# A change to a kernel

A Trainium2 kernel in raw Bass. Each change is traced through the code before it is run; then its result is given, and at the end why.

## The inputs

From the reference program:

~~~python
D_MODEL = 1024
BATCH = 1
SEQ = 512
DEPTH = 1
CHUNK = 64
QBLK = 128
N_HEADS_A = 4
HEAD_DIM_A = 64
V_DIM_A = 2 * HEAD_DIM_A
ATTN_WIDTH = N_HEADS_A * V_DIM_A
CONV_WIDTH = D_MODEL // 2
CONV_K = 31
N_REL_BUCKETS = 32
REL_MAX_DIST = 128
N_GROUPS = 8
EXPERTS_PER_GROUP = 8
N_EXPERTS = N_GROUPS * EXPERTS_PER_GROUP
TOP_K = 2
D_EXPERT = D_MODEL // 2
MOE_BLK = 128
EPS = 1e-6
Q_COLS = N_HEADS_A * 2 * HEAD_DIM_A
K_COLS = N_HEADS_A * 2 * HEAD_DIM_A
V_COLS = ATTN_WIDTH
GLU_COLS = 2 * CONV_WIDTH
GATE_COLS = 2 * D_MODEL
IN_COLS = Q_COLS + K_COLS + V_COLS + GLU_COLS + GATE_COLS
kernel_name = "hybrid_diffattn_conformer_hmoe_block"
_drawn_inputs = setup_inputs
def setup_inputs(seed: int = 0) -> dict:
    key = jax.random.key(seed)
    ks = jax.random.split(key, 26)
    def nrm(k, shape, scale):
        return jax.random.normal(k, shape, jnp.float32) * scale
    L, D = DEPTH, D_MODEL
    return {
        "x": nrm(ks[0], (BATCH, SEQ, D), 1.0),
        "w_in": nrm(ks[1], (L, D, IN_COLS), D ** -0.5),
        "lambda_q1": nrm(ks[2], (L, HEAD_DIM_A), 0.1),
        "lambda_k1": nrm(ks[3], (L, HEAD_DIM_A), 0.1),
        "lambda_q2": nrm(ks[4], (L, HEAD_DIM_A), 0.1),
        "lambda_k2": nrm(ks[5], (L, HEAD_DIM_A), 0.1),
        "g_subln": 1.0 + nrm(ks[6], (L, V_DIM_A), 0.02),
        "rel_bias": nrm(ks[7], (N_REL_BUCKETS, N_HEADS_A), 0.2),
        "w_attn_up": nrm(ks[8], (L, ATTN_WIDTH, D), ATTN_WIDTH ** -0.5),
        "w_dw": nrm(ks[9], (L, CONV_K, CONV_WIDTH), CONV_K ** -0.5),
        "b_dw": nrm(ks[10], (L, CONV_WIDTH), 0.02),
        "g_conv_ln": 1.0 + nrm(ks[11], (L, CONV_WIDTH), 0.02),
        "b_conv_ln": nrm(ks[12], (L, CONV_WIDTH), 0.02),
        "w_conv_pw2": nrm(ks[13], (L, CONV_WIDTH, D), CONV_WIDTH ** -0.5),
        "b_conv_pw2": nrm(ks[14], (L, D), 0.02),
        "w_out": nrm(ks[15], (L, D, D), D ** -0.5),
        "g_mix": 1.0 + nrm(ks[16], (L, D), 0.02),
        "g_ffn": 1.0 + nrm(ks[17], (L, D), 0.02),
        "w_router_group": nrm(ks[18], (L, D, N_GROUPS), D ** -0.5),
        "b_router_group": nrm(ks[19], (L, N_GROUPS), 0.01),
        "w_router_expert": nrm(ks[20], (L, D, N_EXPERTS), D ** -0.5),
        "b_router_expert": nrm(ks[21], (L, N_EXPERTS), 0.01),
        "w_exp_gate": nrm(ks[22], (L, N_EXPERTS, D, D_EXPERT), D ** -0.5),
        "w_exp_up": nrm(ks[23], (L, N_EXPERTS, D, D_EXPERT), D ** -0.5),
        "w_exp_down": nrm(ks[24], (L, N_EXPERTS, D_EXPERT, D), D_EXPERT ** -0.5),
        "g_final": 1.0 + nrm(ks[25], (D,), 0.02),
    }
def setup_inputs(seed=0):
    import zlib
    import numpy as np
    out = dict(_drawn_inputs(seed))
    spreads = {}
    factors = {'g_subln': 10.534,
     'g_conv_ln': 13.082,
     'b_conv_ln': 13.62,
     'b_conv_pw2': 10.194,
     'b_router_group': 25.118,
     'b_router_expert': 30.363,
     'g_final': 7.924,
     'lambda_k2': 2.728,
     'g_ffn': 5.582}
    for name, (base, spread) in spreads.items():
        noise = np.random.default_rng([zlib.crc32(name.encode()), seed]).standard_normal(out[name].shape)
        drawn = base * np.exp(spread * noise) if base else spread * noise
        out[name] = __import__('jax').numpy.asarray(drawn.astype(out[name].dtype))
    for name, factor in factors.items():
        out[name] = (out[name] * factor).astype(out[name].dtype)
    return out
~~~

## The kernel

This version passes the check below. Parts that the changes do not touch are left out, as marked.

~~~python
import math
from contextlib import ExitStack
import numpy as np
import concourse.bass as bass
from concourse import mybir
F32 = mybir.dt.float32
I32 = mybir.dt.int32
U32 = mybir.dt.uint32
F32R = mybir.dt.float32r
ALU = mybir.AluOpType
ACT = mybir.ActivationFunctionType
X = mybir.AxisListType.X
P = 128
SEQ, D = 512, 1024
T = SEQ // P
KD = D // P
CHUNK = 64
HEADS, HD, VD = 4, 64, 128
CW = 512
KC = CW // P
TAPS = 31
EARLY = (18, 10, 5)
BUCKETS, MAX_DIST = 32, 128
GROUPS, EPG = 8, 8
NE = GROUPS * EPG
DE = 512
BLK = 32
NG = P // BLK
NBUF = 3
LEAD = NBUF
STATIC = 4096.0
MAXPOS = 162
ROUNDS = MAXPOS // NBUF
HEAVY = 21
SPACED = 8
# ... lines 36 to 42 stand in the diff
NEG = -3.0e38
FAR = 1.0e6
NBANK = 3
KEEP_BUSY = 7
VEC_ROWS = [("g_mix", KD), ("b_pw2", KD), ("b_dw", KC), ("g_ln", KC), ("b_ln", KC), ("g_sub", 1)]
VEC, NVEC = {}, 0
for _n, _r in VEC_ROWS:
    VEC[_n] = NVEC
    NVEC += _r
CONST = {}
_at = 0
for _n, _w in [("ident", P), ("ones", P), ("pos", BLK), ("slot", 1), ("bucket", 5 * P), ("before", P), ("block", MAXPOS),
               ("flip", P), ("lane8", EPG), ("mask", P), ("turn", MAXPOS), ("class_before", NE), ("class_of", NBUF),
               ("class", 1), ("base", 1), ("expert", 1), ("blocks_min", 1), ("movable", 1), ("tie_row", NE), ("tie", 1),
               ("opposite", 1), ("pos_static", BLK)]:
    CONST[_n] = (_at, _w)
    _at += _w
NCONST = _at
def places():
    taken, free = [], list(range(NE - NBUF))
    for i in range(HEAVY):
        x, d, n = 0.0, 1, i
        while n:
            d *= 2
            x += n % 2 / d
            n //= 2
        c = (0, 1, 2, 2, 1, 0)[i % 6]
        at = min((q for q in free if q % NBUF == c), key=lambda q: (abs(q // NBUF - (2 + 16 * x)), q))
        taken.append(at)
        free.remove(at)
    return taken + free
def constants():
    c = np.zeros((P, NCONST), np.float32)
    def put(name, value):
        a, w = CONST[name]
        value = np.asarray(value, np.float32)
        c[:value.shape[0], a:a + w] = value
    p = np.arange(P)[:, None]
    put("ident", np.eye(P))
    put("flip", np.eye(P)[::-1])
    put("before", p < np.arange(P)[None])
    put("ones", np.ones((P, P)))
    put("pos", np.tile(np.arange(BLK), (P, 1)))
    put("slot", p % BLK - BLK * LEAD)
    put("block", np.tile(np.arange(MAXPOS), (P, 1)))
    pos, rank = np.arange(MAXPOS), np.arange(NE)
    at = np.concatenate([places(), np.arange(NBUF)])
    moving = rank < NE - NBUF
    cls = at[:, None] % NBUF
    turn = np.where(moving, at // NBUF, -1)[:, None]
    put("turn", np.where(pos[None] % NBUF == cls, pos[None] // NBUF, -1))
# ... lines 94 to 106 left out
    put("pos_static", np.tile(STATIC + np.arange(BLK), (P, 1)))
    put("lane8", np.tile(np.arange(EPG), (P, 1)))
    put("mask", np.where(np.arange(P)[None] // CHUNK > p // CHUNK, NEG, 0.0))
    rel = np.arange(5 * P) - (SEQ - 1)
# ... lines 111 to 173 left out
def block_kernel(nc, a, out):
# ... lines 175 to 177 left out
    with ExitStack() as ctx:
# ... lines 179 to 186 left out
        def sem(name):
            return ctx.enter_context(nc.semaphore(name))
        consts = sb("consts", [P, NCONST])
        x, x_r = overlaid("x", [P, T, D])
        h2_sb, hT = overlaid("hT", [P, KD, SEQ])
# ... lines 192 to 204 left out
        late = sb("late", [P, LATE])
        v_sb = work[:, 0:2048].rearrange("p (t n) -> p t n", n=CW)
        conv = work[:, 2048:4096].rearrange("p (c s) -> p c s", s=SEQ)
        strip = work[:, 4096:6144].rearrange("p (h s) -> p h s", s=SEQ)
        pad = work[:, 6144:6144 + KC * (SEQ + TAPS - 1)].rearrange("p (c s) -> p c s", s=SEQ + TAPS - 1)
        g_ffn = sb("g_ffn", [P, D])
        small = sb("small", [P, 512])
        taps_row = late[0:TAPS, 0:512]
        lam_in = late[:, 512:768].rearrange("p (j d) -> p j d", d=HD)
        osq_junk = late[:, 768:1024].rearrange("p (b s) -> p b s", b=2)
        sq2 = late[:, 1024:2048].rearrange("p (b s) -> p b s", b=2)
        ln = late[:, 2048:2560]
        rows29 = late[0:NVEC, 2560:2688]
# ... lines 218 to 228 left out
        ring_r = ring_half_r[:, :, :, :].rearrange("p (r a) b c -> p r (a b) c", r=NRING)
        dense = dense_half[:, :, :, :].rearrange("p a b c -> p (a b c)")
        dense_r = dense_half_r[:, :, :, :].rearrange("p a b c -> p (a b c)")
        gates = dense[:, 0:16 * SEQ].rearrange("p (m s) -> p m s", s=SEQ)
        w_high = {name: ring_r[:, 2, :, :] for name in CHUNKS[:9]}
        w_high["v"] = dense_r[:, 8 * SEQ:16 * SEQ].rearrange("p (c n) -> p c n", n=NW)
        def high_of(n):
            at = (n % 4) * P
            return w_high[PIECES[n][0]][:, :, at:at + P]
        qT = dense[:, 16 * SEQ:20 * SEQ].rearrange("p (m s) -> p m s", s=SEQ)
        kT = dense[:, 20 * SEQ:24 * SEQ].rearrange("p (m s) -> p m s", s=SEQ)
        w_low = {name: ring_r[:, PLACE[name], :, :] for name in CHUNKS[:9]}
        hT_low = x_r[:, :, :].rearrange("p t d -> p (t d)").rearrange("p (c s) -> p c s", s=SEQ)
        xn = dense[:, 0:T * D].rearrange("p (t d) -> p t d", t=T)
        sig_b = scratch[:, 0:2048].rearrange("p (m s) -> p m s", s=SEQ)
        e_sb = scratch[:, 0:1024].rearrange("p (b s) -> p b s", b=2)
        a_sb = scratch[:, 2048:3072].rearrange("p (b s) -> p b s", b=2)
        aT = scratch[:, 3072:4096].rearrange("p (b s) -> p b s", b=2)
        o_raw = work[:, 6144:6144 + HEADS * T * VD].rearrange("p (s v) -> p s v", v=VD)
        gates_r = dense_r[:, 0:16 * SEQ].rearrange("p (m s) -> p m s", s=SEQ)
        w_o1 = dense[:, 16 * SEQ:24 * SEQ].rearrange("p (c n) -> p c n", n=NW)
        w_o1_low = dense_r[:, 16 * SEQ:24 * SEQ].rearrange("p (c n) -> p c n", n=NW)
        u_hi = work_r[:, 4096:6144].rearrange("p (c s) -> p c s", s=SEQ)
        u_lo = work_r[:, 0:2048].rearrange("p (c s) -> p c s", s=SEQ)
        oT_hi, oT_lo = hT[:, 0:HEADS, :], hT[:, HEADS:2 * HEADS, :]
        wide_high = {"pw2": x_r[:, :, :], "up": scratch_r[:, :].rearrange("p (c n) -> p c n", c=KC)}
        wide_low = {name: ring_r[:, PLACE[name], :, :].rearrange("p (c h) n -> p c (h n)", c=KC) for name in ("pw2", "up")}
        def out_high(half, c, n=1):
            at = ((2048, 6144), (0, 4096))[half][c // 4] + c % 4 * NW
            return work_r[:, at:at + n * NW].rearrange("p (c n) -> p c n", n=NW)
        def out_weights(half):
            return w_o1 if half else ring[:, PLACE["o0"], :, :]
        def out_low(half):
            return w_o1_low if half else ring_r[:, PLACE["o0"], :, :]
        h2 = h2_sb[:, :, :].rearrange("p c s -> p (c s)").rearrange("p (t d) -> p t d", t=T)
        late_at = [0]
        def working(n):
            late_at[0] += n
            assert late_at[0] <= LATE
            return late[:, late_at[0] - n:late_at[0]]
        onehot2 = working(2 * T * BLK).rearrange("p (t k s) -> p t k s", t=T, k=2)
        onehots = [working(T * BLK).rearrange("p (t s) -> p t s", t=T) for _ in range(NBUF)]
        rows_sb = working(QCOLS)
        hTb = working(QCOLS)
        gsig, act, actT = working(P), working(P), working(P)
        y_sb = [working(QCOLS) for _ in range(NBUF)]
        w_rows = [router_w[:, 0:SEQ], g_ffn[:, 0:SEQ], g_ffn[:, SEQ:2 * SEQ]]
        g_fin = weights[:, 0, 0:2, :].rearrange("p a n -> p (a n)")
        BUCKET = CONST["bucket"][0]
        NTABLE = MAXPOS + 3 * NE + 2
        w_list = consts[:, BUCKET + NTABLE:BUCKET + NTABLE + 2 * SEQ].rearrange("p (k s) -> p k s", k=2)
# ... lines 280 to 286 stand in the diff
            if len(shape) == 2:
                view = view.rearrange("p (a b) -> p a b", b=shape[1])
            if len(shape) == 3:
                view = view.rearrange("p (a b c) -> p a b c", b=shape[1], c=shape[2])
            return view
        def late_temp(*shape, rows=P):
            return split_view(working(math.prod(shape))[0:rows], shape)
        NR = GROUPS + NE
        logits = split_view(g_ffn[:, 0:T * NR], (T, NR))
        sel = late_temp(T, GROUPS, EPG)
        hot_e = [split_view(onehot2.rearrange("p t k s -> p (t k s)"), (T, NE)), split_view(w_rows[2][:, 0:T * NE], (T, NE))]
        hot_sum = split_view(y_sb[1], (T, NE))
        hot_c = split_view(w_rows[2][:, T * NE:2 * T * NE], (T, NE))
        own, first_b = late_temp(MAXPOS, rows=NE), late_temp(P, rows=NE)
        row_key, cmp, perm, perm_t = (late_temp(NE, rows=NE) for _ in range(4))
        order_cmp, load_hot, nblk_b = (late_temp(NE, rows=NE) for _ in range(3))
        pair_a, ps_s, pair_b, pair_c = (ps(name, [P, 2, 512]) for name in ("pair_a", "scores", "pair_b", "pair_c"))
        bank = [pair_a[:, 0, :], pair_a[:, 1, :], pair_b[:, 0, :]]
        ps_t, ps_o, ps_oT = pair_b[:, 1, :], pair_c[:, 0, :], pair_c[:, 1, :]
        e1_inverse = ps_s[:, 0, 0:1]
        ln_rstd = ps_oT
        conv_sum = [ps_s[:, 0, :], ps_s[:, 1, :], ps_t[:, :], ps_o[:, :]]
        ps_gu, ps_actT = bank[0], bank[0][:, 2 * P:]
        ps_rows, ps_hTb = bank[1], bank[1][:, QCOLS:]
        ps_y, ps_second = ps_s[:, 0, :], ps_s[:, 1, :]
        ps_d, ps_w = pair_b, pair_c
        ps_tables, ps_ranks, ps_loads = ps_oT, ps_o, ps_t[:, 2 * P:]
        ps_add = [bank[2], ps_t, ps_o, ps_oT]
        ps_last = [bank[0], bank[1], ps_y, ps_second]
        pairs = [pair_a, ps_s, pair_b, pair_c]
        def xT_bank(n):
            return (pair_a, pair_b)[n // 2 % 2][:, n % 2, :]
        def add_rows(n):
            return x[:, :, n * P:(n + 1) * P]
        in_const, in_const2, in_small, in_bcast = sem("in_const"), sem("in_const2"), sem("in_small"), sem("in_bcast")
        in_x = [sem(f"in_x{t}") for t in range(T)]
        in_ring = [sem(f"in_ring{i}") for i in range(NRING)]
        in_router = sem("in_router")
        bias_out, in_strip = sem("bias_out"), sem("in_strip")
        tile_done = sem("tile_done")
        bank_out = [sem(f"bank_out{i}") for i in range(NBANK)]
        link_v = sem("link_v")
        link_s = sem("link_s")
        x_sq, x_rms, xn_ready = sem("x_sq"), sem("x_rms"), sem("xn_ready")
        x_sq_s, table_set = sem("x_sq_s"), sem("table_set")
        eps_set, conv_step, var_step = sem("eps_set"), sem("conv_step"), sem("var_step")
        vec_ready, hT_high = sem("vec_ready"), sem("hT_high")
        high_s, high_g, w_split = sem("high_s"), sem("high_g"), sem("w_split")
        u_high, u_low, oT_high = sem("u_high"), sem("u_low"), sem("oT_high")
        pw2_high, pw2_low, up_high, up_low = sem("pw2_high"), sem("pw2_low"), sem("up_high"), sem("up_low")
        out_w_high, out_w_low = sem("out_w_high"), sem("out_w_low")
        m_high, in_o1 = sem("m_high"), sem("in_o1")
        rb_done, rb_ready = sem("rb_done"), sem("rb_ready")
        lam_sum, lam_exp = sem("lam_sum"), sem("lam_exp")
        pad_zero = sem("pad_zero")
        scores_done = sem("scores_done")
        max_ready, exp_ready = sem("max_ready"), sem("exp_ready")
        a_ready, aT_done, aT_ready = sem("a_ready"), sem("aT_done"), sem("aT_ready")
        o_done, o_copied, o_sq = sem("o_done"), sem("o_copied"), sem("o_sq")
        o_mean, o_rms, on_ready = sem("o_mean"), sem("o_rms"), sem("on_ready")
        xc_ready, sq_ready = sem("xc_ready"), sem("sq_ready")
        ln_ready, u_ready = sem("ln_ready"), sem("u_ready")
        gate_ready, merged = sem("gate_ready"), sem("merged")
        x2_sq, x2_rms = sem("x2_sq"), sem("x2_rms")
        h2_ready = sem("h2_ready")
        logits_done, g_exp_in, g_exp = sem("logits_done"), sem("g_exp_in"), sem("g_exp")
        e_exp_in, e_exp = sem("e_exp_in"), sem("e_exp")
        hot_ready, count_done, rank_done = sem("hot_ready"), sem("count_done"), sem("rank_done")
        ranks_in, ranked = sem("ranks_in"), sem("ranked")
        nblk_ready, turns_done = sem("nblk_ready"), sem("turns_done")
        first_ready, first_done = sem("first_ready"), sem("first_done")
        tables_in, tables_done = sem("tables_in"), sem("tables_done")
        xT_done, xT_ready = sem("xT_done"), sem("xT_ready")
        d_spread, d_done, w_spread, w_done, list_ready = (sem("d_spread"), sem("d_done"), sem("w_spread"), sem("w_done"),
                                                          sem("list_ready"))
        w_ready, loop_w = sem("w_ready"), sem("loop_w")
        sums_begun, sums_done, sums_added = sem("sums_begun"), sem("sums_done"), sem("sums_added")
        in_w = [sem(f"in_w{i}") for i in range(3)]
        gu_done, down_done = sem("gu_done"), sem("down_done")
        hot_b, rows_done, rows_ready = sem("hot_b"), sem("rows_done"), sem("rows_ready")
        hTb_done, hTb_ready = sem("hTb_done"), sem("hTb_ready")
        gsig_ready, act_ready = sem("gsig_ready"), sem("act_ready")
        actT_done, actT_ready = sem("actT_done"), sem("actT_ready")
        y_ready = sem("y_ready")
        listed, place_free = sem("listed"), sem("place_free")
        loop_v = sem("loop_v")
        in_gfin = sem("in_gfin")
        z_ready, z_sq, z_rms, fin_ready, out_done = sem("z_ready"), sem("z_sq"), sem("z_rms"), sem("fin_ready"), sem("out_done")
        col = [0]
        def cols(n):
            col[0] += n
            assert col[0] <= 512
            return small[:, col[0] - n:col[0]]
        ssq, rms, rstd = cols(T), cols(T), cols(T)
        lam_dot, lam_e, neg_lam, gsub = cols(2), cols(2), cols(1), cols(1)
        nmax, esum, eratio = cols(4), cols(2 * HEADS * T), cols(2)
        osq, orms, orstd, esum_rec = cols(HEADS * T), cols(HEADS * T), cols(HEADS * T), cols(HEADS * T)
        ssq2, rms2, rstd2 = cols(T), cols(T), cols(T)
        ssq3, rms3, rstd3 = cols(T), cols(T), cols(T)
        wts = cols(2 * T)
        dest = cols(2 * T)
        def small_temp(*shape, rows=P):
            return split_view(cols(math.prod(shape))[0:rows], shape)
        static_at = small_temp(T, NBUF)
        g_e, hot_g, hot_1, hot_2, le = (small_temp(T, EPG) for _ in range(5))
        gbest, code, m1, m2, d_e, gden, eden = (small_temp(T) for _ in range(7))
        ekey, rank_e, eblk, expert_r, blocks, used = (small_temp(1, rows=NE) for _ in range(6))
        unused, first_pos, turn_lo, turn_hi, rounds, own_turns = (small_temp(1, rows=NE) for _ in range(6))
        load_no, load_next, free_after = (small_temp(1, rows=NE) for _ in range(3))
        own_hot, ecmp = small_temp(NBUF, rows=NE), small_temp(SEQ // BLK, rows=NE)
        first_of, rank_of, steps_of, pos_of, slot_of = (small_temp(2 * T) for _ in range(5))
        steps = hot_c.rearrange("p t e -> p (t e)")[:, 0:2 * T * (SEQ // BLK)].rearrange("p (j n) -> p j n", j=2 * T)
        tables = consts[0:1, BUCKET:BUCKET + NTABLE].bitcast(I32)
        loads_at = tables[:, 0:MAXPOS]
        expert_at, base_at, free_at = (tables[:, MAXPOS + n * NE:MAXPOS + (n + 1) * NE] for n in range(3))
        rounds_i, loads_i = (tables[:, MAXPOS + 3 * NE + n:MAXPOS + 3 * NE + n + 1] for n in range(2))
        eps_col = small[:, 511:512]
        w_in = ap("w_in")[0].rearrange("(c p) n -> p c n", p=P)
        OQ, OK, OV, OG = 0, 512, 1024, 1536
        chunk_src = {
            "glu_b": w_in[:, :, OG + CW:OG + 2 * CW], "glu_a": w_in[:, :, OG:OG + CW],
            "q": w_in[:, :, OQ:OQ + NW], "k": w_in[:, :, OK:OK + NW], "v": w_in[:, :, OV:OV + NW],
        }
        for j in range(4):
            at = OG + 2 * CW + j * NW
            chunk_src[f"g{j}"] = w_in[:, :, at:at + NW]
        w_out = ap("w_out")[0].rearrange("(c p) n -> p c n", p=P)
        chunk_src["o0"] = w_out[:, :, 0:NW]
        def static_expert(n):
            return slice(NE - 1 - n, NE - n)
# ... lines 417 to 438 left out
        def _(sp):
# ... lines 440 to 506 left out
            def load_values(n):
                e = sp.value_load(expert_at[0:1, bass.ds(n, 1)], min_val=0, max_val=NE - 1)
                base = sp.value_load(base_at[0:1, bass.ds(n, 1)], min_val=0, max_val=6 * (NBUF - 1))
                free = sp.value_load(free_at[0:1, bass.ds(n, 1)], min_val=1, max_val=MAXPOS)
                return bass.ds(e, 1), base, free
            def load_gate_up(n, e, base, free):
                sp.wait_ge(in_w[0], 16 * n)
                sp.wait_ge(gu_done, free)
                sp.sem_inc(place_free, 1)
# ... lines 516 to 522 left out
            n_loads = sp.value_load(loads_i, min_val=NBUF + 1, max_val=NE)
            with sp.Fori(NBUF, n_loads) as n:
# ... lines 525 to 527 left out
            n_rounds = sp.value_load(rounds_i, min_val=3, max_val=ROUNDS)
            sp.wait_ge(gu_done, NBUF * n_rounds)
# ... lines 530 to 535 left out
        def _(pool):
            pool.memset(pad[:, :, 0:TAPS - 1], 0.0).then_inc(pad_zero, 1)
            def split(n):
                name, j = PIECES[n]
                raw = chunk(name)[:, :, j * P:(j + 1) * P]
                high = high_of(n)
                if n < BY_SCALAR:
                    pool.wait_ge(high_s, n + 1)
                else:
                    chunk_ready(pool, name)
                    tile_ready(pool, *place_user(n))
                    pool.tensor_copy(high, raw).then_inc(high_g, 1)
                    pool.wait_ge(high_g, n + 1 - BY_SCALAR)
                pool.tensor_tensor(w_low[name][:, :, j * P:(j + 1) * P], raw, high.bitcast(F32), ALU.subtract).then_inc(w_split, 1)
            for n in range(len(PIECES)):
                split(n)
                if n == 2:
                    pool.wait_ge(rb_ready, 2)
                    pool.dma_start(bias_dram, scratch[0:HEADS, 0:5 * P]).then_inc(bias_out, 16)
                if n == 3:
                    pool.wait_ge(bias_out, 16)
                    for h in range(HEADS):
                        row = bias_dram[h, 0:SEQ]
                        pool.dma_start(strip[:, h, :],
                                       bass.AP(tensor=row.tensor, offset=row.offset, ap=[[1, P], [1, SEQ]]))\
                            .then_inc(in_strip, 16)
            def u_part(c):
                pool.wait_ge(u_high, c + 1)
                pool.tensor_tensor(u_lo[:, c, :], conv[:, c, :], u_hi[:, c, :].bitcast(F32), ALU.subtract).then_inc(u_low, 1)
            def wide_part(name, j, high, n, low):
                pool.wait_ge(high, n)
                at = slice(j * P, (j + 1) * P)
                pool.tensor_tensor(wide_low[name][:, :, at], chunk(name)[:, :, at], wide_high[name][:, :, at].bitcast(F32),
                                   ALU.subtract).then_inc(low, 1)
            def out_part(q):
                half, c = q // 4, q % 4 * 2
                pool.wait_ge(out_w_high, q + 1)
                pool.tensor_tensor(out_low(half)[:, c:c + 2, :], out_weights(half)[:, c:c + 2, :],
                                   out_high(half, c, 2).bitcast(F32), ALU.subtract).then_inc(out_w_low, 1)
            pool.wait_ge(on_ready, STEPS)
            for c in range(KC):
                u_part(c)
            for m in range(2):
                wide_part("pw2", m + 2, pw2_high, m + 1, pw2_low)
                wide_part("up", m, up_high, m + 1, up_low)
            for m in range(KD):
                if m + 4 < KD:
                    wide_part("pw2", m + 4, pw2_high, m + 3, pw2_low)
                if m + 2 < KD:
                    wide_part("up", m + 2, up_high, m + 3, up_low)
                if m < 4:
# ... lines 587 to 592 stand in the diff
            def link(ins):
                n_link[0] += 1
                ins.then_inc(link_s, 1)
                act_e.wait_ge(link_s, n_link[0])
            act_e.dma_start(consts[:, 0:P], ap("consts")[:, 0:P]).then_inc(in_const, 16)
            act_e.wait_ge(eps_set, 1)
            act_e.activation(rms[:, 0:1], eps_col, ACT.Sqrt, bias=eps_col).then_inc(table_set, 1)
            act_e.wait_ge(table_set, 1)
            for t in range(T):
                if t % 2 == 0:
                    act_e.wait_ge(in_x[t + 1], 16)
                    act_e.activation(xn[:, t + 1, :], x[:, t + 1, :], ACT.Square, scale=D ** -0.5,
                                     accum_out=ssq[:, t + 1:t + 2]).then_inc(x_sq_s, 1)
                    act_e.wait_ge(x_sq, t // 2 + 1)
                else:
                    act_e.wait_ge(x_sq_s, t // 2 + 1)
                act_e.activation(rms[:, t:t + 1], ssq[:, t:t + 1], ACT.Sqrt, bias=eps_col).then_inc(x_rms, 1)
            def copy_bias():
                act_e.wait_ge(rb_done, 1)
                act_e.activation(scratch[0:HEADS, 0:512], ps_s[0:HEADS, 0, :], ACT.Copy).then_inc(rb_ready, 1)
                act_e.activation(scratch[0:HEADS, 512:640], ps_s[0:HEADS, 1, 0:P], ACT.Copy).then_inc(rb_ready, 1)
            def high_part(n):
                name, j = PIECES[n]
                chunk_ready(act_e, name)
                if place_user(n):
                    tile_ready(act_e, *place_user(n))
                act_e.activation(high_of(n), chunk(name)[:, :, j * P:(j + 1) * P], ACT.Copy).then_inc(high_s, 1)
            act_e.wait_ge(vec_ready, 1)
            for c in range(KD):
                tile_ready(act_e, "xT", c)
                act_e.activation(hT[:, c, :], bank_of("xT", c)[:, :], ACT.Copy,
                                 scale=vec[:, VEC["g_mix"] + c:VEC["g_mix"] + c + 1]).then_inc(hT_high, 1)
                if c == 2:
                    high_part(0)
            high_part(1)
            copy_bias()
            for n in range(2, 4):
                high_part(n)
            act_e.wait_ge(bias_out, 16)
            for n, (name, m) in enumerate(GLU):
                if name == "glu_b":
                    tile_ready(act_e, "glu_b", m)
                    act_e.activation(sig_b[:, m, :], bank_of("glu_b", m)[:, :], ACT.Sigmoid)\
                        .then_inc(copied("glu_b", m), 1)
                high_part(4 + n)
            act_e.wait_ge(lam_sum, 2)
            act_e.activation(lam_e, lam_dot, ACT.Exp).then_inc(lam_exp, 1)
            for m in range(HEADS):
                tile_ready(act_e, "q", m)
                act_e.activation(qT[:, m, :], bank_of("q", m)[:, :], ACT.Copy, scale=HD ** -0.5)\
                    .then_inc(copied("q", m), 1)
# ... lines 644 to 797 left out
            for done, banks, rows in ((d_done, ps_d, d_list), (w_done, ps_w, w_list)):
                for k in range(2):
                    act_e.wait_ge(done, k + 1)
                    act_e.activation(rows[:, k, :], banks[:, k, :], ACT.Copy).then_inc(list_ready, 1)
            position(2, 2)
            act_e.wait_ge(listed, 1)
            n_rounds = act_e.value_load(rounds_i, min_val=3, max_val=ROUNDS)
            with act_e.Fori(1, n_rounds) as r:
# ... lines 806 to 814 left out
        def _(dve):
# ... lines 816 to 850 left out
            def conv_products(group):
                for k, c in group:
                    if k:
                        dst = conv[:, c, :] if k == TAPS - 1 else conv_sum[c]
                        dve.wait_ge(conv_step, CONV_AT[k - 1, c] + 1)
                        dve.scalar_tensor_tensor(out=dst, in0=pad[:, c, k:k + SEQ], scalar=taps[:, c, k:k + 1],
                                                 in1=conv_sum[c], op0=ALU.mult, op1=ALU.add).then_inc(conv_step, 1)
                    else:
                        tile_out(dve, "glu_a", c)
                        dve.tensor_scalar(conv_sum[c], pad[:, c, 0:SEQ], taps[:, c, 0:1],
# ... lines 861 to 883 left out
            def add_bias(s):
# ... lines 885 to 887 left out
                link(dve.tensor_tensor(
                    ps_s[:, :, 0:n], ps_s[:, :, 0:n],
                    strip[:, h, SEQ - n:SEQ].unsqueeze(1).to_broadcast([P, 2, n]), ALU.add))
# ... lines 891 to 994 left out
            def first_max(values, best, code, hot):
                link(dve.tensor_reduce(best, values, X, ALU.max))
                link(dve.tensor_tensor(hot, values, over(best, EPG), ALU.is_equal))
                link(dve.scalar_tensor_tensor(out=hot, in0=hot, scalar=-float(EPG), in1=lane8, op0=ALU.mult, op1=ALU.add))
                link(dve.tensor_reduce(code, hot, X, ALU.min))
                link(dve.tensor_tensor(hot, hot, over(code, EPG), ALU.is_equal))
# ... lines 1001 to 1015 left out
            pos8 = const("pos").unsqueeze(1).to_broadcast([P, 2 * T, BLK])
            pos4 = const("pos").unsqueeze(1).to_broadcast([P, T, BLK])
# ... lines 1018 to 1023 left out
            def static_onehot(p):
                pos = const("pos_static").unsqueeze(1).to_broadcast([P, T, BLK])
                dve.tensor_tensor(onehots[p], over(static_at[:, :, NBUF - 1 - p], BLK), pos,
                                  ALU.is_equal).then_inc(hot_b, 1)
            def rank_experts():
# ... lines 1029 to 1033 left out
                link(dve.tensor_scalar(perm, numbers[:, 0:NE], rank_e, None, ALU.is_equal))
                link(dve.tensor_scalar(ecmp, numbers[:, 0:SEQ // BLK], float(BLK), ps_t[0:NE, 0:1], ALU.mult, ALU.is_lt))
                dve.tensor_reduce(eblk, ecmp, X, ALU.add).then_inc(ranks_in, 1)
            def count_turns():
# ... lines 1038 to 1040 left out
                link(dve.tensor_scalar(perm_t, ps_tables[0:NE, 128:128 + NE], const("opposite", NE), None, ALU.is_equal))
                link(dve.tensor_copy(expert_r, ps_tables[0:NE, 17:18]))
                dve.tensor_scalar(nblk_b, ones_e[:, 0:NE], blocks, None, ALU.mult).then_inc(nblk_ready, 1)
            def place_turns():
# ... lines 1045 to 1052 left out
                link(dve.tensor_scalar(first_pos, turn_lo, float(NBUF), const("class", NE), ALU.mult, ALU.add))
                link(dve.tensor_tensor(first_pos, first_pos, unused, ALU.add))
                dve.tensor_scalar(first_b, ones_e, first_pos, None, ALU.mult).then_inc(first_ready, 1)
            def list_loads():
                turn = const("turn", NE)
                link(dve.tensor_scalar(own, turn, turn_hi, None, ALU.is_ge))
                link(dve.scalar_tensor_tensor(out=own, in0=turn, scalar=turn_lo, in1=own, op0=ALU.is_ge, op1=ALU.subtract))
                link(dve.tensor_scalar(free_after, first_pos, float(1 - NBUF), None, ALU.add))
                dve.wait_ge(first_done, 1)
                link(dve.tensor_scalar(order_cmp, ps_tables[0:NE, 192:192 + NE], first_pos, None, ALU.is_lt))
                link(dve.tensor_reduce(load_no, order_cmp, X, ALU.add))
                link(dve.tensor_scalar(load_next, load_no, 1.0, None, ALU.add))
                dve.tensor_scalar(load_hot, numbers[:, 0:NE], load_no, used, ALU.is_equal, ALU.mult).then_inc(tables_in, 1)
            def take_loads():
                dve.wait_ge(tables_done, 1)
                link(dve.tensor_copy(tables[:, MAXPOS:MAXPOS + 3 * NE + 2], ps_tables[0:1, 256:256 + 3 * NE + 2]))
                link(dve.tensor_scalar(loads_at, ps_loads[0:1, 0:MAXPOS], 1.0, None, ALU.max))
                dve.engine_nop().then_inc(listed, 1)
            def place_rows():
                for k in range(2):
                    link(dve.tensor_tensor(hot_c, hot_e[k], ranks, ALU.mult))
                    link(dve.tensor_reduce(rank_of.rearrange("p (t k) -> p t k", k=2)[:, :, k], hot_c, X, ALU.add))
                    link(dve.tensor_tensor(hot_c, hot_e[k],
                                           ps_tables[:, 64:64 + NE].unsqueeze(1).to_broadcast([P, T, NE]), ALU.mult))
                    link(dve.tensor_reduce(first_of.rearrange("p (t k) -> p t k", k=2)[:, :, k], hot_c, X, ALU.add))
                link(dve.tensor_scalar(slot_of, rank_of, 1.0 / BLK, None, ALU.mult))
                link(dve.tensor_tensor(steps, over(slot_of, SEQ // BLK),
                                       const("block")[:, 0:SEQ // BLK].unsqueeze(1).to_broadcast([P, 2 * T, SEQ // BLK]),
                                       ALU.is_ge))
                link(dve.tensor_reduce(steps_of, steps, X, ALU.add))
                link(dve.tensor_scalar(steps_of, steps_of, -1.0, None, ALU.add))
                link(dve.scalar_tensor_tensor(out=pos_of, in0=steps_of, scalar=float(NBUF), in1=first_of,
                                              op0=ALU.mult, op1=ALU.add))
                link(dve.scalar_tensor_tensor(out=slot_of, in0=steps_of, scalar=-float(BLK), in1=rank_of,
                                              op0=ALU.mult, op1=ALU.add))
                link(dve.scalar_tensor_tensor(out=dest, in0=pos_of, scalar=float(BLK), in1=slot_of,
                                              op0=ALU.mult, op1=ALU.add))
                dve.tensor_scalar(dest, dest, -float(BLK * LEAD), None, ALU.add).then_inc(loop_v, 1)
            w_tk = wts.rearrange("p (t k) -> p t k", k=2)
            def weigh_choices():
                dve.wait_ge(g_exp, 1)
                link(dve.tensor_reduce(gden, g_e, X, ALU.add))
                dve.wait_ge(e_exp, 1)
                link(dve.tensor_scalar(eden, d_e, 1.0, None, ALU.add))
                link(dve.tensor_tensor(eden, eden, gden, ALU.mult))
                link(dve.reciprocal(w_tk[:, :, 0], eden))
                link(dve.tensor_tensor(w_tk[:, :, 1], w_tk[:, :, 0], d_e, ALU.mult))
            def spread(rows, values, made):
                for k in range(2):
                    one = values.rearrange("p (t k) -> p t k", k=2)[:, :, k]
                    dve.tensor_tensor(rows[:, k, :].rearrange("p (t s) -> p t s", t=T), over(one, P),
                                      ident.unsqueeze(1).to_broadcast([P, T, P]), ALU.mult).then_inc(made, 1)
            hot_k = onehot2.rearrange("p t k s -> p (t k) s")
            def next_onehot(c, n):
                dve.wait_ge(loop_v, 2 * n + 1)
                dve.wait_ge(hot_b, n + LEAD)
                dve.tensor_tensor(hot_k, over(dest, BLK), pos8, ALU.is_equal).then_inc(loop_v, 1)
# ... lines 1110 to 1125 stand in the diff
                    rows = add_rows(2 * g + half)
                    ins = dve.tensor_tensor(rows, rows, banks[g].rearrange("p (t s) -> p t s", t=T), ALU.add)
                ins.then_inc(sums_added, 1)
            def gate_and_up(p):
                dve.wait_ge(gsig_ready, p + 1)
                dve.tensor_tensor(act, gsig, ps_gu[:, P:2 * P], ALU.mult).then_inc(act_ready, 1)
            dve.wait_ge(rank_done, 1)
            static_places()
            static_onehot(0)
            rank_experts()
            static_onehot(1)
            count_turns()
            static_onehot(2)
            place_turns()
            gate_and_up(0)
            list_loads()
            take_loads()
            place_rows()
            gate_and_up(1)
            dve.wait_ge(loop_v, 1)
            spread(d_list, dest, d_spread)
            dve.wait_ge(d_spread, 2)
            next_onehot(0, 0)
            weigh_choices()
# ... lines 1150 to 1160 stand in the diff
            with dve.Fori(1, n_rounds) as r:
                for c in range(NBUF):
                    p = NBUF * r + c
                    gate_and_up(p)
                    next_onehot((c + 2) % NBUF, p - 1)
# ... lines 1166 to 1172 stand in the diff
                dve.wait_ge(z_rms, t + 1)
                link(dve.reciprocal(rstd3[:, t:t + 1], rms3[:, t:t + 1]))
                dve.scalar_tensor_tensor(out=x[:, t, :], in0=pairs[t][:, :, :].rearrange("p a n -> p (a n)"),
                                         scalar=rstd3[:, t:t + 1], in1=g_fin,
                                         op0=ALU.mult, op1=ALU.mult).then_inc(fin_ready, 1)
            dve.wait_ge(in_gfin, 16)
            for t in range(T):
                final_norm(t)
        @block.tensor
        def _(pe):
            mm = pe.matmul
            def open_tile(kind, m):
                n = AT[kind, m]
                if n >= NBANK:
                    pe.wait_ge(bank_out[n % NBANK], n // NBANK)
                return bank[n % NBANK]
            def split_columns(kind, m, n):
                dst = open_tile(kind, m)
                name, j = PIECES[n]
                low, high = w_low[name][:, :, j * P:(j + 1) * P], high_of(n)
                passes = [(high, hT), (low, hT), (high, hT_low)]
                if n:
                    pe.wait_ge(w_split, n + 1)
                else:
                    pe.wait_ge(high_s, 1)
                for i, (w, rows) in enumerate(passes):
                    if n == 0 and i == 1:
                        pe.wait_ge(w_split, 1)
                    for c in range(KD):
                        if n == 0 and i == 0:
                            pe.wait_ge(hT_high, c + 1)
                        if n == 0 and i == 2:
                            tile_out(pe, "xT", c)
                        last = mm(dst[:, :], w[:, c, :], rows[:, c, :],
                                  start=i + c == 0, stop=i == 2 and c == KD - 1)
                last.then_inc(tile_done, 1)
            pe.wait_ge(in_const, 16)
            pe.wait_ge(in_small, 16 * (len(VEC_ROWS) + 2))
            dst = open_tile("vec", 0)
            pe.transpose(dst[:, 0:NVEC], rows29, ident[0:NVEC, 0:NVEC])
            for c in range(KC):
                last = pe.transpose(dst[:, P + 32 * c:P + 32 * c + TAPS], taps_row[:, c * P:(c + 1) * P],
                                    ident[0:TAPS, 0:TAPS])
            last.then_inc(tile_done, 1)
            def bias_rows():
                pe.wait_ge(in_const2, 16)
                at, w = CONST["bucket"]
                mm(ps_s[0:HEADS, 0, :], rb_sb[:, :], consts[0:BUCKETS, at:at + SEQ], start=True, stop=True)
                mm(ps_s[0:HEADS, 1, 0:P], rb_sb[:, :], consts[0:BUCKETS, at + SEQ:at + w], start=True, stop=True)\
                    .then_inc(rb_done, 1)
            first = [open_tile("xT", c) for c in range(2)]
# ... lines 1224 to 1403 left out
            def gather(p, c):
                pe.wait_ge(hot_b, p + 1)
                for t in range(T):
                    for g in range(NG):
                        last = mm(ps_rows[g * BLK:(g + 1) * BLK, 0:QCOLS], onehots[c][:, t, :],
# ... lines 1409 to 1415 left out
            def gate_up(p, c, loads):
# ... lines 1417 to 1419 left out
                for r in range(KD):
                    rows = hTb[:, r % 2 * P + r // 2 * BLK:r % 2 * P + (r // 2 + 1) * BLK]
                    at = 6 * c + r // 4
                    for g in range(NG):
                        cols = slice(g // 2 * 256 + g % 2, g // 2 * 256 + 256, 2)
                        last = mm(ps_gu[g * BLK:(g + 1) * BLK, 0:2 * P].rearrange("p (a n) -> p a n", a=2),
# ... lines 1426 to 1430 left out
            def down(p, c, loads):
                pe.wait_ge(actT_ready, p + 1)
                pe.wait_ge(in_w[2], 16 * loads)
                for k in range(NG):
                    for g in range(NG):
                        last = mm(ps_y[g * BLK:(g + 1) * BLK, 0:QCOLS], actT[:, k * BLK:(k + 1) * BLK],
# ... lines 1437 to 1460 left out
            def spread_rows():
                for spread, done, banks, rows in ((d_spread, d_done, ps_d, d_list), (w_spread, w_done, ps_w, w_list)):
# ... lines 1463 to 1465 left out
            def sum_experts(half, banks):
                for j in range(NBUF):
                    for g in range(NG):
                        rows = slice(g * BLK, (g + 1) * BLK)
                        last = mm(banks[g], y_sb[j][rows, half * P:(half + 1) * P], w_rows[j][rows, :],
                                  start=j == 0, stop=j == NBUF - 1)
                last.then_inc(sums_done, 1)
            def sum_round(n, half, banks):
                if half == 0:
                    pe.wait_ge(y_ready, NBUF * n)
                    pe.wait_ge(w_ready, NBUF * n + 1)
                pe.wait_ge(sums_added, 2 * n + half)
                pe.sem_inc(sums_begun, 1)
# ... lines 1479 to 1496 left out
            for p in range(LEAD):
                lead(p)
            pe.wait_ge(listed, 1)
            pe.wait_ge(list_ready, 4)
            pe.sem_inc(sums_done, 1)
            n_rounds = pe.value_load(rounds_i, min_val=3, max_val=ROUNDS)
            with pe.Fori(1, n_rounds) as r:
                for c in range(NBUF):
                    p = NBUF * r + c
                    loads = pe.value_load(loads_at[0:1, bass.ds(p, 1)], min_val=1, max_val=NE)
# ... lines 1507 to 1515 left out
            sum_round(n_rounds, 0, ps_add)
            sum_experts(1, ps_last)
            for t in range(T):
                pe.wait_ge(sums_added, 2 * n_rounds + 2)
# ... lines 1520 to 1525 left out
def kernel(**inputs):
# ... lines 1527 to 1535 left out
    a["consts"] = nc.dram_tensor("in_consts", (P, NCONST), F32, kind="ExternalInput").ap()
    out = nc.dram_tensor("out_0", (1, SEQ, D), F32, kind="ExternalOutput").ap()
# ... lines 1538 to 1540 left out
~~~

## The check

Each version is built for the chip and then run in the instruction-level simulator with its race detector on. The run must end, and the outputs must be finite and agree with the reference within bounds. A version can fail by a data race, a semaphore race, a deadlock, NaN or inf, wrong values, a read of memory that it has not written, or a refusal by the build. The simulator fills memory that was never written with NaN and refuses most reads of bytes that still belong to an earlier tile. The race detector takes semaphore waits and drains, with what follows from them, as order. Queue order serves between TensorE's matmuls and transposes, except in the row-tile case below; on another engine it does not order a compute instruction's write after an earlier compute instruction's read, whatever the distance. It also counts as data races, when nothing orders them, two engines on one PSUM bank and 32-partition quadrant, reads included; two matmuls from different row tiles of one tiling mode into one bank and quadrant; and two Pool instructions in which different Q7 cores both read or both write the same 16 partitions, the cores being counted from each operand's start partition. A wait on an engine's compute instruction covers its earlier compute instructions. Most reads of SBUF or PSUM bytes last written under another tensor's name are refused, padding included.

## Change 1, to the kernel above

~~~diff
--- before.py
+++ after.py
@@ -36,7 +36,7 @@
 QCOLS = D // NG
 UNUSED = 4096.0
 WORK = 6144 + KC * (SEQ + TAPS - 1)
-LATE = 3700
+LATE = 3850
 NW = 512
 EPS = 1e-6
 LAM_INIT = 0.8 - 0.6 * math.exp(0.0)
@@ -280,7 +280,8 @@
         assert BUCKET + NTABLE + 2 * SEQ <= CONST["tie_row"][0]
         slot_at = const("slot")
         d_list = late[:, late_at[0]:late_at[0] + 2 * SEQ].rearrange("p (k s) -> p k s", k=2)
-        assert late_at[0] + 2 * SEQ <= LATE
+        second = late[:, late_at[0] + 2 * SEQ:late_at[0] + 3 * SEQ]
+        assert late_at[0] + 3 * SEQ <= LATE
         def h2T(t):
             return scratch[:, t * D:(t + 1) * D].rearrange("p (c s) -> p c s", s=P)
         def split_view(view, shape):
@@ -587,6 +588,26 @@
                     out_part(m)
             for q in range(4, 8):
                 out_part(q)
+            def weigh_slots(p, c):
+                pool.wait_ge(loop_w, 3 * p + 1)
+                pool.wait_ge(w_ready, p + 1)
+                pool.scalar_tensor_tensor(out=w_rows[c], in0=d_list[:, 0, :], scalar=slot_at, in1=w_list[:, 0, :],
+                                          op0=ALU.is_equal, op1=ALU.mult).then_inc(loop_w, 1)
+                pool.scalar_tensor_tensor(out=second, in0=d_list[:, 1, :], scalar=slot_at, in1=w_list[:, 1, :],
+                                          op0=ALU.is_equal, op1=ALU.mult).then_inc(loop_w, 1)
+                pool.wait_ge(loop_w, 3 * p + 3)
+                pool.tensor_tensor(w_rows[c], w_rows[c], second, ALU.add).then_inc(w_ready, 1)
+                pool.tensor_scalar(slot_at, slot_at, float(BLK), None, ALU.add).then_inc(loop_w, 1)
+            pool.wait_ge(list_ready, 4)
+            pool.sem_inc(loop_w, 1)
+            pool.sem_inc(w_ready, 1)
+            for p in range(LEAD):
+                weigh_slots(p, p)
+            n_rounds = pool.value_load(rounds_i, min_val=3, max_val=ROUNDS)
+            with pool.Fori(1, n_rounds) as r:
+                pool.wait_ge(sums_done, 2 * r + 1)
+                for c in range(NBUF):
+                    weigh_slots(NBUF * r + c, c)
         @block.scalar
         def _(act_e):
             n_link = [0]
@@ -1110,16 +1131,6 @@
                 dve.wait_ge(loop_v, 2 * n + 2)
                 dve.tensor_tensor(onehots[c], onehot2[:, :, 0, :], onehot2[:, :, 1, :], ALU.add).then_inc(hot_b, 1)
                 dve.tensor_scalar(dest, dest, -float(BLK), None, ALU.add).then_inc(loop_v, 1)
-            def weigh_slots(p, c):
-                dve.wait_ge(loop_w, 3 * p + 1)
-                dve.wait_ge(w_ready, p + 1)
-                dve.scalar_tensor_tensor(out=w_rows[c], in0=d_list[:, 0, :], scalar=slot_at, in1=w_list[:, 0, :],
-                                         op0=ALU.is_equal, op1=ALU.mult).then_inc(loop_w, 1)
-                dve.scalar_tensor_tensor(out=ps_second, in0=d_list[:, 1, :], scalar=slot_at, in1=w_list[:, 1, :],
-                                         op0=ALU.is_equal, op1=ALU.mult).then_inc(loop_w, 1)
-                dve.wait_ge(loop_w, 3 * p + 3)
-                dve.tensor_tensor(w_rows[c], w_rows[c], ps_second, ALU.add).then_inc(w_ready, 1)
-                dve.tensor_scalar(slot_at, slot_at, float(BLK), None, ALU.add).then_inc(loop_w, 1)
             def add_half(number, half, banks):
                 dve.wait_ge(sums_done, number)
                 for g in range(NG):
@@ -1150,11 +1161,6 @@
             spread(w_list, wts, w_spread)
             gate_and_up(2)
             next_onehot(1, 1)
-            dve.wait_ge(list_ready, 4)
-            dve.sem_inc(loop_w, 1)
-            dve.sem_inc(w_ready, 1)
-            for p in range(LEAD):
-                weigh_slots(p, p)
             dve.wait_ge(xT_ready, 2 * T)
             dve.sem_inc(sums_added, 2)
             n_rounds = dve.value_load(rounds_i, min_val=3, max_val=ROUNDS)
@@ -1166,7 +1172,6 @@
                     if c == 0:
                         add_half(2 * r, 0, ps_add)
                         add_half(2 * r + 1, 1, ps_add)
-                    weigh_slots(p, c)
             add_half(2 * n_rounds, 0, ps_add)
             add_half(2 * n_rounds + 1, 1, ps_last)
             def final_norm(t):
~~~

### Trace

1. The hunks, in order.
   - `LATE` goes from 3700 to 3850, which adds 600 bytes per partition to `late`.
   - `second` is a new 512-column view in `late`, after `d_list`, with its assert.
   - Pool gains `weigh_slots`, a `list_ready` wait, two `sem_inc`, three leading calls, a `value_load` and a `Fori` waiting on `sums_done`. These touch `w_rows`, `second`, `slot_at`, `d_list`, `w_list`, `loop_w` and `w_ready`.
   - DVE loses the `weigh_slots` function, whose scratch was `ps_second`.
   - DVE loses its `list_ready` wait, the two `sem_inc` and the three leading calls.
   - DVE loses the call at the end of each loop trip.

2. Layout of `late`. Before `d_list`: `onehot2` 256, `onehots` 384 (640), `rows_sb` 256 (896), `hTb` 256 (1152), three P-wide tiles (1536), `y_sb` 768 (2304). `d_list` is 2304:3328 and `second` is 3328:3840. The assert gives 3840 <= 3850.

3. Do the later `late_temp` calls, which also start at 2304, run into `second`? They are `sel` 256, `own` 162, `first_b` 128, four of 64 (256) and three of 64 (192), so 994. They end at 3298, below 3328. The printed early views of `late` end at 2688. Lines 218 to 228 are left out and could hold another.

4. Space. Growth is 600 bytes per partition. The tensor list is partly left out, including the weights overlay, so the total cannot be formed. This remains an open risk.

5. Operands on Pool. `w_rows` (`router_w`, `g_ffn`), `d_list`, `w_list`, `slot_at` and `second` are all SBUF. The old scratch `ps_second` was PSUM, which the Trainium skill's PSUM page denies to GpSimd; the new code replaced it. All operands start at partition 0 with 128 rows, so each Q7 core touches only its own 16 partitions. The Trainium skill does not say whether Pool accepts `scalar_tensor_tensor` with a pointer scalar and `is_equal`; no printed line forbids it.

6. First reads by Pool. `d_list` and `w_list` are last written by ACT copies, each with `.then_inc(list_ready, 1)`, four in all. `pool.wait_ge(list_ready, 4)` needs all four. `slot_at` comes with `consts`; its DMA is ordered well before through the same chain. `second` is written before the add reads it.

7. `value_load(rounds_i, ...)` on Pool has no `listed` wait. Can it read early? DVE runs `take_loads`, whose copy is closed by `link`, then `spread(d_list, ...)` and `spread(w_list, ...)`. ACT's last copy waits for `w_done`, which PE gives after the spread. `list_ready` at 4 therefore follows the tables' writes.

8. First writes to `w_rows`. `w_rows[2]` also holds `hot_e[1]`, `hot_c` and `steps`. DVE's last printed uses are in `place_rows`, ending in `loop_v`, before `d_spread`. `logits` in `w_rows[1]` is used earlier still. PE's router and count matmuls precede `d_done`. The `list_ready` wait covers them all.

9. Semaphores by hand.
   - p=0: `loop_w` 1 and `w_ready` 1 from the `sem_inc` lines. The two products bring `loop_w` to 3, and the wait is `3 * p + 3` = 3. The add gives `w_ready` 2 and the slot step gives `loop_w` 4.
   - p=1: waits 4 and 2, both needing the previous trip's completions, so `second` and `slot_at` are free and current.
   - p=2 ends with `loop_w` 10, `w_ready` 4.
   - p=3: waits 10 and 4.
   - Every threshold equals the full count issued so far, so no alternative increment meets it. DVE no longer increments either semaphore.

10. Reuse of `w_rows` against PE. PE starts with `sums_done` 1. Round 1 sums round 0's rows: it waits for `w_ready` 3*1+1 = 4, and its two halves bring `sums_done` to 2 and 3. Pool at r=1 waits for 3, so both halves have read all three `w_rows`. The call lines of `sum_round` inside the loop are left out, but DVE's `add_half(2 * r, ...)` and `add_half(2 * r + 1, ...)` fix the same numbering. At r=5 Pool waits for 11 and the slots are p=15..17.
    - Last: with n_rounds=3, Pool's r=2 waits for 5 and writes p=6..8, reaching `w_ready` 10. PE's final `sum_round(3, 0, ps_add)` waits for 10. Both engines finish.

11. Could this be a cycle? Pool waits only on PE sums of rows it already produced. PE also waits for `sums_added`, which DVE raises after PE's previous sums. DVE waits on nothing from Pool here. No later Pool work is blocked.

12. Waits lost on DVE. `list_ready` ordered DVE after ACT's reads of `pair_b` and `pair_c`. DVE next touches those banks in `add_half`, after `sums_done` 2, and PE passed its own `list_ready` 4 before that. `gate_and_up` uses bank 0 only.

13. Did PE use `w_ready` as evidence of DVE progress? `sum_experts(1, ps_last)` overwrites banks 0 and 1, `ps_y` and `ps_second`. Its `y_ready` wait of 3n follows the last `down`, hence `actT_ready`, hence `act_ready`, hence DVE's last read of `ps_gu`. `ps_second` has no DVE writer any more. At n=1, `ps_add` overwrites the banks of `ps_loads` and `ps_tables`; DVE's reads precede `d_spread`, so `list_ready` closes it.

14. Does DVE's earlier advance harm `onehots`? `next_onehot((c + 2) % NBUF, p - 1)` writes the buffer of gather p-1, after `gate_and_up(p)` has waited for `gsig_ready` p+1. That follows gate_up p on PE, behind gather p-1. The `hot_b` and `loop_v` counts do not involve `loop_w`.

15. Values. The same fp32 compare, multiply and add are done, with `slot_at` stepped by 32 per position. These integers and products with 0 or 1 are exact.

16. Weighing. No printed line leaves an access unordered, and no count is short. The riskiest new access is Pool's overwrite of `w_rows` while PE sums, closed by `pool.wait_ge(sums_done, 2 * r + 1)`. What remains is unseen: the SBUF total, and Pool's acceptance of the fused instruction. The forecast is a pass, with a build refusal as the next most likely result.

Verdict before the run: it passes the check (chance of passing: 77 in 100).

### Result

The version was refused by the build.

~~~text
ValueError: I-418: Engine Pool is invalid for TensorScalarPtr instruction. Must be DVE. A scalar_tensor_tensor runs only on the Vector engine (DVE), and the compiler refuses the program. Use nc.vector.scalar_tensor_tensor
  line 1543, in kernel: block_kernel(nc, a, out)
  line 536, in block_kernel: @block.gpsimd
  line 605, in _: weigh_slots(p, p)
  line 594, in weigh_slots: pool.scalar_tensor_tensor(out=w_rows[c], in0=d_list[:, 0, :], scalar=slot_at, in1=w_list[:, 0, :],
~~~

## Trying a fix

The build refuses the first instruction of Pool's `weigh_slots`, reached from the leading call `weigh_slots(p, p)`: `scalar_tensor_tensor` becomes TensorScalarPtr and is limited to DVE. Change 1 moved two of these from DVE to Pool, so the one into `second` has the same fault. Step 5 raised the question but did not settle it. A repair that keeps the weighing on Pool must form each compare and product with permitted instructions. `tensor_tensor` already runs there, so `slot_at` is broadcast over SEQ columns for `is_equal`, and a second `tensor_tensor` multiplies in place. Each product reads its compare's result, so it needs a wait. With two compares, two products and the slot step, `loop_w` rises by 5 per position: waits are 5p+1, 5p+3 and 5p+5, and the position ends at 5p+6. `w_ready` is unchanged.

~~~diff
--- before.py
+++ after.py
@@ -590,11 +590,13 @@
                 out_part(q)
             def weigh_slots(p, c):
-                pool.wait_ge(loop_w, 3 * p + 1)
+                pool.wait_ge(loop_w, 5 * p + 1)
                 pool.wait_ge(w_ready, p + 1)
-                pool.scalar_tensor_tensor(out=w_rows[c], in0=d_list[:, 0, :], scalar=slot_at, in1=w_list[:, 0, :],
-                                          op0=ALU.is_equal, op1=ALU.mult).then_inc(loop_w, 1)
-                pool.scalar_tensor_tensor(out=second, in0=d_list[:, 1, :], scalar=slot_at, in1=w_list[:, 1, :],
-                                          op0=ALU.is_equal, op1=ALU.mult).then_inc(loop_w, 1)
-                pool.wait_ge(loop_w, 3 * p + 3)
+                slots = slot_at.to_broadcast([P, SEQ])
+                pool.tensor_tensor(w_rows[c], d_list[:, 0, :], slots, ALU.is_equal).then_inc(loop_w, 1)
+                pool.tensor_tensor(second, d_list[:, 1, :], slots, ALU.is_equal).then_inc(loop_w, 1)
+                pool.wait_ge(loop_w, 5 * p + 3)
+                pool.tensor_tensor(w_rows[c], w_rows[c], w_list[:, 0, :], ALU.mult).then_inc(loop_w, 1)
+                pool.tensor_tensor(second, second, w_list[:, 1, :], ALU.mult).then_inc(loop_w, 1)
+                pool.wait_ge(loop_w, 5 * p + 5)
                 pool.tensor_tensor(w_rows[c], w_rows[c], second, ALU.add).then_inc(w_ready, 1)
                 pool.tensor_scalar(slot_at, slot_at, float(BLK), None, ALU.add).then_inc(loop_w, 1)
~~~

Neither refused instruction remains, and every new read or overwrite follows a wait on the full `loop_w` count: 1, 3, 5, then 6 for the next position. No storage is added and the values are the same, since the compare gives 0 or 1. Open risks are Pool's acceptance of `is_equal` in `tensor_tensor`, the pool `tensor_scalar` that steps `slot_at`, and the enlarged `late`. These outweigh any ordering risk, but a pass is the likelier outcome. Chance of passing: 80 in 100.

The patched version was refused by the build.

~~~text
AssertionError: tensor_tensor on nc.gpsimd: is_equal with in0 dt.float32, in1 dt.float32 and out dt.float32 has no Pool-engine datapath: with a floating-point out the Pool engine runs only pow, or add, subtract and mult on floating-point inputs (neuron-cc: NCC_IBIR766 "the Pool engine only supports pow/add/subtract/mult for float TensorTensor", or NCC_IXCG966 / NCC_IXCG083 when in0 is a 32- or 64-bit integer); use nc.vector.tensor_tensor
  line 1545, in kernel: block_kernel(nc, a, out)
  line 536, in block_kernel: @block.gpsimd
  line 607, in _: weigh_slots(p, p)
  line 595, in weigh_slots: pool.tensor_tensor(w_rows[c], d_list[:, 0, :], slots, ALU.is_equal).then_inc(loop_w, 1)
~~~

### A second try, on top of the first

The run shows that the first fault is gone, but its patch fell short: the `tensor_tensor` compare put in place of the fused instruction is refused in turn. The message names `is_equal` with float32 inputs and output; with a floating-point output, Pool's `tensor_tensor` runs only pow, or add, subtract and mult on floating-point inputs. The first compare writes `w_rows[c]`; the second one, into `second`, is the same slip. The mult and add forms are among those allowed. A repair that stays on Pool has to make the compare another way. `tensor_scalar` has one tensor input and takes `slot_at` as its per-partition scalar, so neither the broadcast nor a second tensor is needed. It replaces each compare one for one, so the 5 increments per position and the waits at 5p+1, 5p+3 and 5p+5 stay.

~~~diff
--- before.py
+++ after.py
@@ -592,7 +592,6 @@
                 pool.wait_ge(loop_w, 5 * p + 1)
                 pool.wait_ge(w_ready, p + 1)
-                slots = slot_at.to_broadcast([P, SEQ])
-                pool.tensor_tensor(w_rows[c], d_list[:, 0, :], slots, ALU.is_equal).then_inc(loop_w, 1)
-                pool.tensor_tensor(second, d_list[:, 1, :], slots, ALU.is_equal).then_inc(loop_w, 1)
+                pool.tensor_scalar(w_rows[c], d_list[:, 0, :], slot_at, None, ALU.is_equal).then_inc(loop_w, 1)
+                pool.tensor_scalar(second, d_list[:, 1, :], slot_at, None, ALU.is_equal).then_inc(loop_w, 1)
                 pool.wait_ge(loop_w, 5 * p + 3)
                 pool.tensor_tensor(w_rows[c], w_rows[c], w_list[:, 0, :], ALU.mult).then_inc(loop_w, 1)
~~~

Pool's `tensor_tensor` now runs only mult and add here, and the compares are plain `tensor_scalar` with one pointer scalar, not the refused `scalar_tensor_tensor`. Values, storage and counts are unchanged: position 0 waits for 1, 3 and 5 and ends at 6. The main risk is that Pool also refuses `is_equal` or a pointer scalar in `tensor_scalar`; the enlarged `late` and an ordering fault that the refusals hid are smaller ones. A pass is likelier. Chance of passing: 82 in 100.

The patched version passed the check.

The run confirms that the build accepts `tensor_scalar` with `ALU.is_equal` and the pointer `slot_at` on Pool, and that the check finds no ordering fault at `5 * p + 1`, `5 * p + 3` and `5 * p + 5`; the patched version was not run on a chip. The patch cures the fault. It gives up only the fused form: each position has two more Pool instructions and one more wait, while the weighing stays on Pool.

## Why change 1 failed

The deciding rules come from the build. A `scalar_tensor_tensor` runs only on the Vector engine. The first try met a second rule: for a floating-point output, Pool's `tensor_tensor` has no compare. Before the change neither rule was touched, because DVE issued every printed `scalar_tensor_tensor`, and Pool's printed `tensor_tensor` lines only subtracted.

On a chip. The build refuses this version, so no program exists and nothing reaches a chip.

The trace in hindsight. Step 5 went wrong. It reached the deciding question, then closed it with "no printed line forbids it", taking the absence of a rule for permission. The printed code gave a hint: every printed `scalar_tensor_tensor` before the change is issued by `dve`, while Pool's printed compute is `memset`, `tensor_copy` and `tensor_tensor`. That is a warning, not proof; the rule itself is the compiler's. Step 16 named the instruction as a remaining risk but still forecast a pass.

The first try made a similar slip one level down: it took Pool's `tensor_tensor` with subtract as a sign that the same instruction would take `is_equal`.

Step 10's closing example, n_rounds=3, is the smallest loop that `min_val=3` admits, and its counts are right. The layout recount holds: 2304 before `d_list`, 3328 before `second`, 3840 at its end, against 3850. Step 9's `loop_w` counts 1, 3, 4 and 10 recount correctly for the refused version, which was never run; in the patched version the count starts at 1 and is 16 after the three leading calls. The patched version keeps the `w_ready` and `sums_done` waits and the layout of `late`, and it passed, so the space that step 4 left open sufficed.

To carry over. When a change moves a compute instruction from the Vector engine to Pool, check that the opcode itself, with its ALU operation and dtypes, is allowed on Pool, not only that its operands are in SBUF; `scalar_tensor_tensor` and a floating-point `tensor_tensor` with `is_equal` are refused there, while the patched version compares with `tensor_scalar` and multiplies with `tensor_tensor`.
